# A change to a kernel

A Trainium2 kernel in raw Bass. Each change is traced through the code before it is run; then its result is given, and at the end why.

## The inputs

From the reference program:

~~~python
D_MODEL = 1024
BATCH = 1
SEQ = 1024
DEPTH = 1
CHUNK = 64
D_POOL = D_MODEL // 2
POOL_WINDOWS = (2, 4, 8, 16)
POOL_GROUPS = len(POOL_WINDOWS)
POOL_GC = D_POOL // POOL_GROUPS
D_MLSTM = D_MODEL // 2
N_HEADS = 4
HEAD_DIM = D_MLSTM // N_HEADS
CONV_K = 4
N_GROUPS = 4
EXPERTS_PER_GROUP = 8
N_EXPERTS = N_GROUPS * EXPERTS_PER_GROUP
TOP_K = 2
D_EXPERT = D_MODEL // 2
MOE_BLOCK = 128
EPS = 1e-6
SPLIT_SIZES = (D_POOL, D_MLSTM, D_MLSTM, D_MLSTM, D_MLSTM, N_HEADS, N_HEADS, D_MODEL, D_MODEL)
N_IN = sum(SPLIT_SIZES)
DEPTH_2 = 2
D_INNER = 2 * D_MODEL
N_BRANCH = 4
BRANCH_W = D_INNER // N_BRANCH
HGRN_HEADS = 4
RET_HEADS = 4
RET_DECAY_EXP0 = 5.0
ROPE_BASE = 10000.0
SSM_HEAD_DIM = 64
SSM_HEADS = BRANCH_W // SSM_HEAD_DIM
SSM_GROUPS = 2
SSM_STATE = 128
SSM_CONV = 4
SSM_CONV_CH = BRANCH_W + 2 * SSM_GROUPS * SSM_STATE
SSM_DT_MIN = 0.001
SSM_DT_MAX = 0.1
GLA_HEADS = 4
GLA_KEY_W = BRANCH_W // 2
GLA_LOWRANK = 16
GLA_GATE_TEMP = 16.0
def setup_inputs(seed=0):
    out = dict(first_inputs(seed))
    for name, value in second_inputs(seed + 1).items():
        if name != "x":
            out[name + "_2"] = value
    return out
def setup_inputs(seed=0):
    import zlib
    import numpy as np
    out = dict(_drawn_inputs(seed))
    spreads = {}
    factors = {'b_rg': 8.0, 'ssm_a_log_2': 3.661, 'ssm_d_2': 8.0, 'ssm_norm_g_2': 2.908}
    for name, (base, spread) in spreads.items():
        noise = np.random.default_rng([zlib.crc32(name.encode()), seed]).standard_normal(out[name].shape)
        drawn = base * np.exp(spread * noise) if base else spread * noise
        out[name] = jnp.asarray(drawn.astype(out[name].dtype))
    for name, factor in factors.items():
        out[name] = (out[name] * factor).astype(out[name].dtype)
    return out
~~~

## The kernel

This version passes the check below. Parts that the changes do not touch are left out, as marked.

~~~python
from contextlib import ExitStack
import numpy as np
import concourse.bass as bass
from concourse import mybir
F32 = mybir.dt.float32
F32R = mybir.dt.float32r
I32 = mybir.dt.int32
U32 = mybir.dt.uint32
ALU = mybir.AluOpType
ACT = mybir.ActivationFunctionType
AX = mybir.AxisListType.X
EPS = 1e-6
# ... lines 13 to 17 left out
C_ID, C_ONE, C_CAUS, C_POSM, C_NEGM, C_STR, C_IOTA, C_TOK, C_BLK = 0, 128, 256, 384, 512, 640, 768, 896, 904
C_PCNT, C_PM, C_EPS, C_LNS, C_END = 952, 1016, 1018, 1019, 1020
P1 = {"g_mix": 0, "g_ffn": 8, "g_final": 16, "g_head": 24, "pscale": 28, "convq": 32, "convk": 48, "b_i": 64, "b_f": 65}
P1N = 66
P2 = {"norm_g": 0, "b_ada": 8, "hg": 32, "rg": 36, "sg": 40, "gg": 44, "convw": 48, "convb": 80, "dtb": 88, "alog": 89,
      "dskip": 90, "bgk": 94, "lb0": 96, "lb1": 100, "fin": 104}
P2N = 112
SHARED = {
    "gate_rows": "rows fabs flog fcum ig_rel wi_log em_log kw_log sp_log m_scan fmix lb_dif vec",
    "gate_exps": "act end_decay fln fmln wi_exp em_exp kw_exp sp_exp c_silu lb_sig aneg dln w_end cl ecu ksig",
    "head_steps": "mdif masked qd m_turned m_state zsums zabs zmax zden zsum zv zr z hm mv_ones mv_sum mv",
    "head_acts": "zsq zrs eexp qk_silu",
# ... lines 30 to 37 stand in the diff
    "ssd_out": "yskip qb ysum yz ynorm",
    "ssd_acts": "BT PR pexp sT sdec",
    "ssd_sums": "sT_turn sdec_mm bt_turn pr_mm x_turn ib_mm qb_mm gk_mm",
    "rotary": "rsin rot rmask rcos kd",
    "level_factors": "fac qfac_last kfac_last",
# ... lines 43 to 48 stand in the diff
    "rest": "xg_lo h_lo y_lo wo_lo h_scaled mg_lo",
    "expert_sums": "xT_turn gu_half gu_mm hT2_turn yo_half yo_mm fold_mm",
    "expert_acts": "xT_hi we_hi gate_silu hT_hi yb",
    "expert_steps": "xT_lo we_lo hid hT2 picks yl folded",
    "conv": "conv conv2 gkb",
}
HOME = {signal: name for name, signals in SHARED.items() for signal in signals.split()}
class Marks:
    def __init__(self):
        self.sem, self.n, self.place, self.dry = {}, {}, {}, True
    def up(self, signal, *key, by=1):
        name = HOME.get(signal, signal)
        n = self.n[name] = self.n.get(name, 0) + by
        assert not self.dry or (signal,) + key not in self.place
        self.place[(signal,) + key] = n
        return self.sem.get(name), by
    def at(self, signal, *key):
        if self.dry:
            return None, 1
        return self.sem[HOME.get(signal, signal)], self.place[(signal,) + key]
class Room:
    def __init__(self, pieces):
        self.free = [(p, ()) for p in pieces]
# ... lines 72 to 80 left out
    def give(self, key, *ends):
        self.free.append((self.has[key], ends))
# ... lines 83 to 93 left out
def c8(t):
    return t.rearrange("p (c t) -> p c t", t=128)
# ... lines 96 to 116 left out
def build(nc, d, out):
    ctx = ExitStack()
    with ctx:
# ... lines 120 to 135 left out
        CT = sb("CT", [128, C_END])
# ... lines 137 to 139 left out
        SM = sb("SM", [128, 256])
# ... lines 141 to 152 left out
        up, at = marks.up, marks.at
        wa = Room(range(NT))
        banks = Room(range(8))
# ... lines 156 to 158 left out
        def tl(*key):
            i = wa.has[key]
            return WA[:, i * 1024:(i + 1) * 1024]
# ... lines 162 to 164 left out
        def ps(*key):
            return bank_aps[banks.has[key]]
        def free(e, room, *key):
            for end in room.was[key]:
                e.wait_ge(*at(*end))
        def brief(*key, end):
            banks.take(*key)
            banks.give(key, end)
        ident = CT[:, C_ID:C_ID + 128]
        ones = CT[:, C_ONE:C_ONE + 128]
# ... lines 175 to 202 left out
        def scalar_squares(a, U):
# ... lines 204 to 206 left out
            for k in range(2):
                free(a, wa, "sq", tag, k)
                for i in range(2):
                    a.wait_ge(*at("yz", U, k, i))
                    a.activation(half(tl("sq", tag, k), i), half(tl("y", U, k), i), ACT.Square).then_inc(*up("squared", tag, k, i))
        def scalar_between(a, U):
# ... lines 213 to 217 left out
            a.wait_ge(*at("sq_summed", tag))
            for i in range(2):
                a.activation(half(r, i), ps("rms", tag, i), ACT.Ln, scale=1.0 / 256, bias=eps).then_inc(*up("rms_ln", tag, i))
            a.wait_ge(*at("rms_ln", tag, 1))
            a.activation(r, r, ACT.Exp, scale=-0.5).then_inc(*up("rms", tag))
        def vector_squares(v, U):
# ... lines 224 to 226 left out
            for i in range(2):
                sq = half(tl("sq", tag, 1), i)
                v.wait_ge(*at("squared", tag, 1, i))
                v.tensor_tensor(sq, half(tl("sq", tag, 0), i), sq, ALU.add).then_inc(*up("sq_added", tag, i))
        def tensor_between(t, U):
# ... lines 232 to 238 left out
                m = t.matmul(ps("rms", tag, i), ones, half(tl("sq", tag, 1), i), start=True, stop=True)
            m.then_inc(*up("sq_summed", tag))
        def token_half(i):
            return slice(i * 512, (i + 1) * 512)
        def plan_squares(tag, i, held=False):
# ... lines 244 to 248 left out
            for j in range(4):
# ... lines 250 to 253 left out
                else:
                    wa.give(("sq", tag, i, j), ("sq_summed", tag, 7, i))
        def square_of(tag, k, i):
            return half(tl("sq", tag, i, k // 2), k % 2)
        def scalar_square(a, tag, k, i):
            if k % 2 == 0:
                free(a, wa, "sq", tag, i, k // 2)
            a.activation(square_of(tag, k, i), X[:, k, token_half(i)], ACT.Square).then_inc(*up("squared", tag, k, i))
        def scalar_root(a, tag, i):
# ... lines 263 to 265 left out
            a.wait_ge(*at("sq_summed", tag, 7, i))
            a.activation(r, ps("rms", tag, i), ACT.Ln, scale=1.0 / 1024, bias=eps).then_inc(*up("rms_ln", tag, i))
            a.wait_ge(*at("rms_ln", tag, i))
            a.activation(r, r, ACT.Exp, scale=-0.5).then_inc(*up("rms", tag, i))
        def vector_square_added(v, tag, k, i):
            if k == 1:
                v.wait_ge(*at("squared", tag, 0, i))
            else:
                v.wait_ge(*at("sq_added", tag, k - 1, i))
            v.wait_ge(*at("squared", tag, k, i))
            sq = square_of(tag, k, i)
            v.tensor_tensor(sq, square_of(tag, k - 1, i), sq, ALU.add).then_inc(*up("sq_added", tag, k, i))
        def tensor_square_sums(t, tag, i):
            free(t, banks, "rms", tag, i)
            t.wait_ge(*at("sq_added", tag, 6, i))
            t.matmul(ps("rms", tag, i), ones, square_of(tag, 6, i), start=True, stop=False)
            t.wait_ge(*at("squared", tag, 7, i))
            t.matmul(ps("rms", tag, i), ones, square_of(tag, 7, i), start=False, stop=True).then_inc(*up("sq_summed", tag, 7, i))
        def tensor_square_sum(t, tag, k, i):
            if k == 0:
                free(t, banks, "rms", tag, i)
            t.wait_ge(*at("squared", tag, k, i))
            t.matmul(ps("rms", tag, i), ones, square_of(tag, k, i), start=k == 0, stop=k == 7).then_inc(*up("sq_summed", tag, k, i))
# ... lines 289 to 302 left out
        def scalar_chunk_square(a, c):
            free(a, wa, "sq", "mid", c)
            a.wait_ge(*at("x_moe", c, 1))
            a.activation(c8(tl("sq", "mid", c)), X[:, :, c * 128:(c + 1) * 128], ACT.Square).then_inc(*up("squared", "mid", c))
        def tensor_gain_sum(t, c):
# ... lines 308 to 311 left out
            t.wait_ge(*at("squared", "mid", c))
            for k in range(8):
                o = t.matmul(ps("rms", ("l", 0), c // 4)[:, c % 4 * 128:(c % 4 + 1) * 128],
                             GAIN[:, k:k + 1].broadcast_to([128, 128]), c8(tl("sq", "mid", c))[:, k, :], start=k == 0, stop=k == 7)
            o.then_inc(*up("gain_sum", c))
        def tensor_chunk_sum(t, c):
            if c % 4 == 0:
                free(t, banks, "rms", "mid", c // 4)
            for k in range(8):
                o = t.matmul(ps("rms", "mid", c // 4)[:, c % 4 * 128:(c % 4 + 1) * 128], ones, c8(tl("sq", "mid", c))[:, k, :],
                             start=k == 0, stop=k == 7)
            o.then_inc(*up("sq_summed", "mid", c))
# ... lines 324 to 329 left out
            a.activation(r, ps("rms", ("l", 0), i), ACT.Ln, scale=1.0 / 1024, bias=EPS2).then_inc(*up("rms_ln", ("l", 0), i))
            a.wait_ge(*at("rms_ln", ("l", 0), i))
            a.activation(r, r, ACT.Exp, scale=-0.5).then_inc(*up("rms", ("l", 0), i))
        def scalar_middle_root(a):
            r = tl("r", "mid")
            free(a, wa, "r", "mid")
            for i in range(2):
                a.wait_ge(*at("sq_summed", "mid", 4 * i + 3))
                a.activation(half(r, i), ps("rms", "mid", i), ACT.Ln, scale=1.0 / 1024, bias=eps).then_inc(*up("rms_ln", "mid", i))
# ... lines 339 to 361 left out
        FIRST = 32
# ... lines 363 to 365 left out
        def moe_plan():
# ... lines 367 to 369 left out
            brief("scale", 1, end=("row_scale", 1))
            for c in (2, 3, 4):
                plan_row(c)
            brief("warm", 0, end=("warm", 0))
            banks.take("rank")
            banks.give(("rank",), ("route", "rk"))
            banks.give(("logit",), ("route", "scaled"))
            for c in (5, 6, 7):
                plan_row(c)
            brief("warm", 1, end=("warm", 1))
            brief("table", end=("tab_gate",))
            brief("warm", 2, end=("warm", 2))
            for nm, key, end in (("hot", ("PL",), ("dest",)), ("places", ("wrt",), ("hT_turn", 7, 1))):
                wa.give(key, end)
# ... lines 384 to 390 stand in the diff
            loose_pieces()
            coming = [("wg", j, p) for j in range(2) for p in range(4)]
            for j in range(FIRST):
                coming += [("wd", j, p) for p in range(2)]
                if j + 2 < FIRST:
                    coming += [("wg", j + 2, p) for p in range(4)]
            def loads():
# ... lines 398 to 400 left out
            for j in range(FIRST + 1):
# ... lines 402 to 405 left out
                if j < FIRST:
                    brief("gate", j, end=("hid", j))
                    brief("up", j, end=("hid", j))
                    if j:
                        rounds.take(*part(j - 1, 4))
                    expert_given(j, 0)
                    expert_given(j, 1)
                    if j:
                        rounds.take(*part(j - 1, 5))
                    if j + 1 < FIRST:
                        rounds.take(*part(j + 1, 0))
                    expert_given(j, 2)
                    expert_given(j, 3)
                    if j + 1 < FIRST:
                        rounds.take(*part(j + 1, 1))
                        rounds.take(*part(j + 1, 2))
                    else:
                        rounds.take(*part(j, 4))
                        rounds.take(*part(j, 5))
# ... lines 425 to 435 left out
                if j + 1 < FIRST:
                    rounds.take(*part(j + 1, 3))
# ... lines 438 to 450 left out
            for j in range(FIRST, NB):
# ... lines 452 to 456 left out
                for p in range(5):
                    rounds.take(*part(j, p))
# ... lines 459 to 466 left out
                rounds.take(*part(j, 5))
# ... lines 468 to 479 left out
            ready = [i for i in fixed if i not in late] + late
            for n in range(16):
                wa.take_piece(ready[n], "ya", n // 2, n % 2)
                wa.was["ya", n // 2, n % 2] = fixed[ready[n]]
# ... lines 484 to 489 left out
            brief("warm", 3, end=("warm", 3))
            banks.take("rms", ("l", 0), 0)
            for c in range(4):
                wa.give(("ya", c, 1), ("ya_sum", c))
                wa.give(("ya", c, 0), ("yT_mm", c, 1))
                wa.take("sq", "mid", c)
# ... lines 496 to 502 left out
            for c in range(4):
                wa.give(("sq", "mid", c), ("sq_summed", "mid", c))
        def plan_second_half():
# ... lines 506 to 510 left out
            for c in range(4, 8):
                plan_turned_back(c)
                wa.take("sq", "mid", c)
# ... lines 514 to 570 left out
        def part(j, p):
# ... lines 572 to 612 left out
        def views():
            if "gl" in RT:
                return RT
            R, r3, EH = tl("R"), tl("r3"), tl("EH")
            tab = r3[:, 256:912]
# ... lines 618 to 632 left out
        def moe_sync(s):
# ... lines 634 to 648 left out
            V = views()
            s.wait_ge(*at("n_blocks"))
            s.wait_ge(*at("block_e"))
# ... lines 652 to 666 left out
        def vector_expert_split(v, j, p):
            v.wait_ge(*at("we_hi", j, p))
            v.tensor_tensor(rest_of(j, p), raw_piece(*part(j, p)), rounded(j, p).bitcast(F32), ALU.subtract).then_inc(
# ... lines 670 to 673 left out
        def vector_router(v):
# ... lines 675 to 677 left out
            v.tensor_tensor(w, w, g.unsqueeze(2).broadcast_to([128, 8, 36]), ALU.mult).then_inc(*up("router"))
            vector_diagonal(v, 0)
        def vector_diagonal(v, n):
            g = PV[:, P1["g_ffn"] + 4 * n:P1["g_ffn"] + 4 * n + 4]
            o = tl("r", "ffn")[:, 0:512] if n else tl("wrt")[:, 512:1024]
            if n:
                v.wait_ge(*at("scale_mm", 0))
                v.wait_ge(*at("normed", "ffn", 7, 0))
            v.tensor_tensor(o.rearrange("p (k n) -> p k n", n=128), ident.unsqueeze(1).broadcast_to([128, 4, 128]),
                            g.unsqueeze(2).broadcast_to([128, 4, 128]), ALU.mult).then_inc(*up("diag_g", n))
        def vector_row_scale(v, i):
# ... lines 689 to 691 left out
            v.wait_ge(*at("scale_mm", i))
            v.tensor_scalar(rcol[:, 4 * i:4 * i + 4], ps("scale", i)[:, 0:4], 1.0, None, ALU.mult).then_inc(*up("row_scale", i))
        def tensor_row_scale(t, i):
# ... lines 695 to 699 left out
            o.then_inc(*up("scale_mm", i))
        def tensor_logits(t, c, k):
            b, w = ps("logit"), tl("wrt")
            if (c, k) == (0, 0):
                free(t, banks, "logit")
                t.wait_ge(*at("router"))
# ... lines 706 to 709 left out
            if (c, k) == (7, 7):
                o.then_inc(*up("logit_mm"))
# ... lines 712 to 714 left out
        def tensor_row(t, c):
            for i in range(2):
# ... lines 717 to 719 left out
                else:
                    t.wait_ge(*at("diag_g", i))
# ... lines 722 to 728 left out
                o.then_inc(*up("hT_turn", c, i))
        def moe_scalar(a):
            V = views()
            def row(c):
                free(a, wa, "stg", c)
                if c == 4:
                    a.wait_ge(*at("row_scale", 1))
                for i in range(2):
                    a.wait_ge(*at("hT_turn", c, i))
# ... lines 738 to 764 left out
            def close(j):
# ... lines 766 to 770 left out
                for i in range(2):
                    a.activation(half(yb, i), ps("yo", j, i), ACT.Identity, scale=V["tab"][:, 48 + j:49 + j]).then_inc(*up("yb", j, i))
# ... lines 773 to 782 left out
            a.wait_ge(*at("tab_gate"))
# ... lines 784 to 828 left out
        def tensor_warm(t, place, times):
            free(t, banks, "warm", place)
            for _ in range(times):
                o = t.matmul(ps("warm", place), ones, CT[:, 0:512], start=True, stop=True)
            o.then_inc(*up("warm", place))
        def moe_tensor(t):
            V = views()
# ... lines 836 to 844 left out
            b, OH = ps("rank"), V["EH"][:, 512:800]
            free(t, banks, "rank")
            t.wait_ge(*at("route", "OH"))
            t.wait_ge(*at("route", "none"))
            t.matmul(b[:, 0:288], strict, OH, start=True, stop=False)
            for j in range(8):
                n = 8 - j
                o = t.matmul(b[:, (j + 1) * 32:288].rearrange("p (c n) -> p c n", n=32), ones,
                             OH[:, j * 32:(j + 1) * 32].unsqueeze(1).broadcast_to([128, n, 32]), start=False, stop=j == 7)
            o.then_inc(*up("rank_mm"))
            for c in (5, 6, 7):
# ... lines 856 to 868 stand in the diff
                    free(t, banks, "xT", j, i)
                    for q in range(4):
                        o = t.transpose(ps("xT", j, i)[:, q * 128:(q + 1) * 128],
                                        tl("xr", j)[:, (4 * i + q) * 128:(4 * i + q + 1) * 128], ident)
                    o.then_inc(*up("xT_turn", j, i))
            def hidden(j, between=None):
                hi, lo = (tl_rounded("xT", j, n) for n in range(2))
# ... lines 876 to 964 left out
        def moe_gpsimd(g):
            V = views()
            g.wait_ge(*at("tab_ix"))
            for n in range(4):
                g.wait_ge(*at(f"h2_out{n}", 2 * n + 1))
            def block(j):
# ... lines 971 to 973 left out
                g.indirect_dma_start(out=tl("xr", j), out_offset=None, in_=h2d, in_offset=bass.IndirectOffsetOnAxis(
                    ap=V["TI"][:, j:j + 1].bitcast(U32), axis=0)).then_inc(*up(gsem(j), "xr", j, by=16))
            for j in range(FIRST):
                block(j)
            g.wait_ge(*at("n_blocks"))
# ... lines 979 to 998 left out
        def moe_vector(v):
            V = views()
            gl, el, goh, es, far = (V[nm] for nm in ("gl", "el", "goh", "es", "far"))
            w = tl("wrt")
            blk = CT[:, C_BLK:C_BLK + 32]
            free(v, wa, "r3")
            v.tensor_scalar(far, blk, 31.0 * 128.0, None, ALU.subtract).then_inc(*up("route", "far"))
            free(v, wa, "EH")
            v.tensor_scalar(V["EH"][:, 768:800], blk, 0.0, None, ALU.mult).then_inc(*up("route", "none"))
# ... lines 1008 to 1010 left out
            v.wait_ge(*at("logit_mm"))
            v.wait_ge(*at("row_scale", 1))
            v.tensor_tensor(V["L"], ps("logit")[:, 0:288].rearrange("p (c n) -> p c n", n=36),
                            V["rcol"].unsqueeze(2).broadcast_to([128, 8, 36]), ALU.mult).then_inc(*up("route", "scaled"))
            v.wait_ge(*at("route", "scaled"))
            v.tensor_tensor(V["L"], V["L"], w[:, 288:324].unsqueeze(1).broadcast_to([128, 8, 36]), ALU.add).then_inc(*up("logits"))
            v.wait_ge(*at("logits"))
            def first_max(vals, n, mx, oh, ix, tag):
                io = iota[:, 0:n].unsqueeze(1).broadcast_to([128, 8, n])
                v.tensor_reduce(mx, vals, AX, ALU.max).then_inc(*up("route", tag, 0))
                v.wait_ge(*at("route", tag, 0))
                v.tensor_tensor(oh, vals, mx.unsqueeze(2).broadcast_to([128, 8, n]), ALU.is_lt).then_inc(*up("route", tag, 1))
                v.wait_ge(*at("route", tag, 1))
                v.scalar_tensor_tensor(out=oh, in0=oh, scalar=1000.0, in1=io, op0=ALU.mult, op1=ALU.add).then_inc(*up("route", tag, 2))
                v.wait_ge(*at("route", tag, 2))
                v.tensor_reduce(ix, oh, AX, ALU.min).then_inc(*up("route", tag, 3))
                v.wait_ge(*at("route", tag, 3))
                v.tensor_tensor(oh, io, ix.unsqueeze(2).broadcast_to([128, 8, n]), ALU.is_equal).then_inc(*up("route", tag, 4))
# ... lines 1029 to 1031 left out
            v.tensor_tensor(xx, el, goh.unsqueeze(3).broadcast_to([128, 8, 4, 8]), ALU.mult).then_inc(*up("route", "xx"))
            v.wait_ge(*at("route", "xx"))
            v.tensor_reduce(es, xx.rearrange("p c g n -> p c n g"), AX, ALU.add).then_inc(*up("route", "es"))
# ... lines 1035 to 1037 left out
            v.scalar_tensor_tensor(out=e2, in0=oh1, scalar=-3.0e38, in1=es, op0=ALU.mult, op1=ALU.add).then_inc(*up("route", "e2"))
            v.wait_ge(*at("route", "e2"))
            first_max(e2, 8, m2, oh2, V["i2"], "e2")
            v.tensor_tensor(o12, oh1, oh2, ALU.add).then_inc(*up("route", "o12"))
            EH = V["EH"]
            def spread(oh, n):
                return v.tensor_tensor(EH[:, n * 256:(n + 1) * 256].rearrange("p (c g n) -> p c g n", c=8, g=4),
                                       oh.unsqueeze(2).broadcast_to([128, 8, 4, 8]), goh.unsqueeze(3).broadcast_to([128, 8, 4, 8]),
# ... lines 1046 to 1048 left out
            v.tensor_tensor(V["ge"], gl, V["gm"].unsqueeze(2).broadcast_to([128, 8, 4]), ALU.subtract).then_inc(*up("route", "ge"))
            GT, ex, den = V["GT"], V["ex"], V["den"]
            v.tensor_tensor(ex, m2, m1, ALU.subtract).then_inc(*up("route", "ex"))
            spread(oh1, 0)
            spread(oh2, 1).then_inc(*up("route", "EH"))
# ... lines 1054 to 1058 left out
            v.tensor_scalar(den, ex, 1.0, None, ALU.add).then_inc(*up("route", "den"))
# ... lines 1060 to 1064 left out
            v.tensor_tensor(GT[:, 1, :], GT[:, 0, :], ex, ALU.mult).then_inc(*up("gates"))
            vector_gains(v)
            bounds_vector(v, 0)
            ci, pad, pend, poff = V["cnt"], V["pad"], V["pend"], V["poff"]
            b = ps("rank")
            v.wait_ge(*at("rank_mm"))
            v.tensor_scalar(ci, b[:, 256:288], 127.0, None, ALU.add).then_inc(*up("route", "ci"))
            v.wait_ge(*at("route", "ci"))
            v.tensor_scalar(ci, ci, 7, None, ALU.arith_shift_right).then_inc(*up("route", "cs"))
            v.wait_ge(*at("route", "cs"))
            v.tensor_scalar(pad, ci, -1.0, 0.0, ALU.add, ALU.max).then_inc(*up("route", "pad"))
            v.wait_ge(*at("route", "pad"))
            v.tensor_tensor_scan(pend, ones[:, 0:32], pad, 0.0, ALU.mult, ALU.add).then_inc(*up("route", "pend"))
            v.wait_ge(*at("route", "pend"))
            v.tensor_tensor(poff, pend, pad, ALU.subtract).then_inc(*up("route", "poff"))
            v.wait_ge(*at("route", "poff"))
            v.wait_ge(*at("route", "far"))
            v.scalar_tensor_tensor(out=poff, in0=poff, scalar=128.0, in1=far, op0=ALU.mult, op1=ALU.subtract).then_inc(
# ... lines 1083 to 1087 left out
            v.scalar_tensor_tensor(out=jump.rearrange("p (c n) -> p c n", n=32), in0=b[:, 0:256].rearrange("p (c n) -> p c n", n=32),
                                   scalar=128.0, in1=poff.unsqueeze(1).broadcast_to([128, 8, 32]), op0=ALU.is_ge,
                                   op1=ALU.mult).then_inc(*up("route", "jumps"))
            v.tensor_tensor(rk.rearrange("p (c n) -> p c n", n=32), b[:, 0:256].rearrange("p (c n) -> p c n", n=32),
                            blk.unsqueeze(1).broadcast_to([128, 8, 32]), ALU.add).then_inc(*up("route", "rk"))
            v.wait_ge(*at("route", "rk"))
            v.tensor_tensor(rk, rk, jump, ALU.add).then_inc(*up("route", "place"))
# ... lines 1095 to 1097 left out
            v.tensor_tensor(x.rearrange("p (k n) -> p k n", k=2), rk.unsqueeze(1).broadcast_to([128, 2, 256]),
                            EH[:, 0:512].rearrange("p (k n) -> p k n", k=2), ALU.mult).then_inc(*up("route", "pl"))
            v.wait_ge(*at("route", "pl"))
            v.tensor_reduce(DS, x.rearrange("p (c n) -> p c n", n=32), AX, ALU.add).then_inc(*up("route", "ds"))
            v.wait_ge(*at("route", "ds"))
            v.tensor_scalar(DI, DS, 1.0, None, ALU.mult).then_inc(*up("dest"))
            v.wait_ge(*at("dest"))
# ... lines 1105 to 1112 left out
            v.tensor_scalar(away[:, 0:16], DS, -1.0, float(NB * 128), ALU.mult, ALU.add).then_inc(*up("route", "away"))
# ... lines 1114 to 1117 left out
            v.tensor_tensor(DS, DS, away[:, 16:32], ALU.add).then_inc(*up("route", "ds2"))
            v.wait_ge(*at("route", "ds2"))
            v.tensor_scalar(DI, DS, 1.0, None, ALU.mult).then_inc(*up("route", "rows"))
            v.wait_ge(*at("gates"))
            for k in range(2):
                hot, places = c8(tl("hot", k)), tl("places", k)[:, 0:768].rearrange("p (c n) -> p c n", n=96)
                jj = EH[:, k * 384:(k + 1) * 384].rearrange("p (c n) -> p c n", n=48)
                pb, jb = (V[nm][:, 8 * k:8 * k + 8].unsqueeze(2) for nm in ("pb", "jb"))
                v.tensor_tensor(jj, iota[:, 0:48].unsqueeze(1).broadcast_to([128, 8, 48]), jb.broadcast_to([128, 8, 48]),
                                ALU.is_equal).then_inc(*up("route", "jj", k))
                free(v, wa, "hot", k)
# ... lines 1129 to 1143 stand in the diff
            v.tensor_tensor(w_, pend.unsqueeze(1).broadcast_to([128, 16, 32]), iota[:, 0:16].unsqueeze(2).broadcast_to([128, 16, 32]),
                            ALU.is_le).then_inc(*up("route", "le"))
            v.wait_ge(*at("route", "le"))
# ... lines 1147 to 1152 stand in the diff
                    v.wait_ge(*at("xT_hi", j, i))
                    v.tensor_tensor(half(tl_rounded("xT", j, 1), i), ps("xT", j, i), half(tl_rounded("xT", j, 0), i).bitcast(F32),
                                    ALU.subtract).then_inc(*up("xT_lo", j, i))
            def gate(j):
                hid = half(tl("hid", j), 0)
                v.wait_ge(*at("gate_silu", j))
                v.tensor_tensor(hid, hid, ps("up", j), ALU.mult).then_inc(*up("hid", j))
            def turn(j):
                v.wait_ge(*at("hT_hi", j))
                v.tensor_tensor(half(tl_rounded("hid", j), 0), ps("hT2", j), half(tl_rounded("hid", j), 1).bitcast(F32),
                                ALU.subtract).then_inc(*up("hT2", j))
            vector_expert_split(v, 0, 2)
            vector_expert_split(v, 0, 3)
            bounds_vector(v, 2)
            start(0)
            for j in range(FIRST + 1):
# ... lines 1169 to 1188 left out
                if j == FIRST - 1:
# ... lines 1190 to 1193 left out
                    v.tensor_tensor(c8(tl_rounded("picks")), iota.unsqueeze(1).broadcast_to([128, 8, 128]),
                                    V["tok"].unsqueeze(2).broadcast_to([128, 8, 128]), ALU.is_equal).then_inc(*up("picks"))
            v.wait_ge(*at("n_blocks"))
# ... lines 1197 to 1207 left out
            for i in range(2):
                v.wait_ge(*at("yb", FIRST - 1, i))
                v.scalar_tensor_tensor(out=half(tl_rounded("yl"), i), in0=ps("yo", FIRST - 1, i), scalar=V["tab"][:, 47 + FIRST:48 + FIRST],
                                       in1=half(tl_rounded("yb", FIRST - 1), i).bitcast(F32), op0=ALU.mult, op1=ALU.subtract).then_inc(
# ... lines 1212 to 1287 left out
        def wsp(layer, n, part=0):
# ... lines 1289 to 1318 left out
        def vector_split(v, layer, n):
            hi, lo = parts(layer, n)
            v.wait_ge(*at("w_hi", layer, n))
            v.tensor_tensor(lo, raw_of(layer, n), hi.bitcast(F32), ALU.subtract).then_inc(*up("w_lo", layer, n))
# ... lines 1323 to 1347 left out
        def tensor_half(t, layer, n, i, right=lambda k, hs: (HH[:, k, hs], HL[:, k, hs]), ready=None, between=()):
# ... lines 1349 to 1351 left out
            for k in range(8):
                if ready:
                    t.wait_ge(*at(*ready(k, i)))
# ... lines 1355 to 1435 left out
        def sync_emit(s, U, n, ready):
            i = BRANCH[U % 12] + n
            if i not in (6, 7):
                s.wait_ge(*at(*ready))
# ... lines 1440 to 1445 left out
        def tensor_turn(t, U, src, ready):
            t.wait_ge(*at(*ready))
# ... lines 1448 to 1519 left out
        def tensor_norm(t, U, n):
            if U % 12 == 11:
                for i in range(2):
                    free(t, banks, "om", U, n, i)
                    t.wait_ge(*at("osq", U, n, i))
                    t.matmul(ps("om", U, n, i), ones, half(tl("osq", U, n), i), start=True, stop=True).then_inc(*up("om_mm", U, n, i))
# ... lines 1526 to 1530 left out
            for i in range(2):
                t.wait_ge(*at("osq_lo", U, n, i))
                t.matmul(ps("om", U, n, i), ones_rounded, half(tl_rounded("osq", U, n), i), start=False, stop=True).then_inc(
                    *up("om_mm", U, n, i))
        def gpsimd_norm(g, U, n):
            free(g, wa, "orms", U, n)
            for i in range(2):
                sq, hi = half(tl("osq", U, n), i), half(tl_rounded("orms", U, n), i)
                g.wait_ge(*at("osq", U, n, i))
                g.tensor_copy(hi, sq).then_inc(*up("osq_hi", U, n, i))
                g.wait_ge(*at("osq_hi", U, n, i))
                g.tensor_tensor(half(tl_rounded("osq", U, n), i), sq, hi.bitcast(F32), ALU.subtract).then_inc(*up("osq_lo", U, n, i))
# ... lines 1543 to 1594 left out
        def scalar_decays(a, U, l):
            E = tl("E", U, l)
            if l == 0:
                E = E.rearrange("p (j b) -> p j b", b=2)[:, :, 1]
# ... lines 1599 to 1654 left out
        def tensor_decay(t, U):
# ... lines 1656 to 1669 left out
            def products(l):
                h = 1 << l
                E = tl("E", U, l)
# ... lines 1673 to 1726 left out
        def vector_decay(v, U):
# ... lines 1728 to 1746 left out
            for l in range(6):
# ... lines 1748 to 1750 left out
                if l == ends_at(U):
                    free(v, wa, "F", U)
                    v.tensor_tensor(c8(tl("F", U)), c8(cum)[:, :, 127:128].broadcast_to([128, 8, 128]), c8(cum), ALU.subtract).then_inc(
# ... lines 1754 to 1774 left out
        def vector_logsig_sum(v, tag, dst, src, e):
            v.wait_ge(*at("fln", *tag))
            v.scalar_tensor_tensor(out=dst, in0=src, scalar=0.0, in1=e, op0=ALU.min, op1=ALU.subtract).then_inc(*up("flog", *tag))
# ... lines 1778 to 1849 left out
        def vector_prep_h(v, U):
# ... lines 1851 to 1868 left out
            if U >= 12:
# ... lines 1870 to 1873 left out
                v.tensor_scalar(e, f, LB[:, 4 + h:5 + h], LB[:, h:h + 1], ALU.add, ALU.subtract).then_inc(*up("vec", "fapart", U))
# ... lines 1875 to 2015 left out
        def vector_core_r(v, U):
# ... lines 2017 to 2024 left out
            for i in range(2):
                v.wait_ge(*at("scores", U, 0, i))
                v.tensor_tensor(c8(half(tl("P", U, 0), i)), c8(ps("base", U, 0, i)),
                                dm[:, h * 128:(h + 1) * 128].unsqueeze(1).broadcast_to([128, 4, 128]), ALU.mult).then_inc(
# ... lines 2029 to 2077 left out
        def mixer_start_sync(s):
# ... lines 2079 to 2084 left out
            s.dma_start(CT[:, :], d["ct"]).then_inc(*up("consts", "ct", by=16))
# ... lines 2086 to 2095 left out
        def tensor_start_sum(t, k, i):
            t.wait_ge(*at("squared", M, k, i))
            t.matmul(ps("rms", M, i), ones, start_slot("sq", k), start=k == 0, stop=k == 7).then_inc(*up("sq_summed", M, k, i))
        def tensor_first_scale(t, i):
# ... lines 2100 to 2102 left out
                o = t.matmul(ps("first_scale", i)[:, c:c + 1], half(tl("r", M), i)[0:1, c * 128:(c + 1) * 128], ones[0:1, 0:1],
                             start=True, stop=True)
            o.then_inc(*up("first_scale_mm", i))
        first_scale = SM[:, 192:200]
        def mixer_start_scalar(a):
# ... lines 2108 to 2111 left out
            def square(k, i):
                if i:
                    a.wait_ge(*at("sq_summed", M, k, 0))
                a.activation(start_slot("sq", k), X[:, k, i * 512:(i + 1) * 512], ACT.Square).then_inc(*up("squared", M, k, i))
            def root(i):
                r = half(tl("r", M), i)
                a.wait_ge(*at("sq_summed", M, 7, i))
                a.activation(r, ps("rms", M, i), ACT.Ln, scale=1.0 / 1024, bias=eps).then_inc(*up("rms_ln", M, i))
# ... lines 2120 to 2144 left out
        def scalar_first_values(a, i):
# ... lines 2146 to 2148 left out
            a.wait_ge(*at("first_scale", i))
            for q in range(4 * i, 4 * i + 4):
# ... lines 2151 to 2154 left out
                a.activation(dst, src, ACT.Identity, scale=first_scale[:, q:q + 1]).then_inc(*up("copied", "mv", 0, q))
        def mixer_start_vector(v):
            def rest_gained(k, i):
                hs = slice(i * 512, (i + 1) * 512)
                v.wait_ge(*at("xg_hi", k, i))
                v.scalar_tensor_tensor(out=tl_rounded("xl", k)[:, hs], in0=X[:, k, hs], scalar=p1("g_mix", k),
                                       in1=HH[:, k, hs].bitcast(F32), op0=ALU.mult, op1=ALU.subtract).then_inc(*up("xg_lo", k, i))
# ... lines 2162 to 2167 left out
            def rest(k, i):
# ... lines 2169 to 2171 left out
                v.tensor_tensor(HL[:, k, hs], start_slot("h", k), HH[:, k, hs].bitcast(F32), ALU.subtract).then_inc(
# ... lines 2173 to 2179 left out
            for i in range(2):
# ... lines 2181 to 2188 left out
                v.wait_ge(*at("first_scale_mm", i))
                v.tensor_scalar(first_scale[:, 4 * i:4 * i + 4], ps("first_scale", i)[:, 0:4], 1.0, None, ALU.mult).then_inc(
# ... lines 2191 to 2312 left out
        def vector_row_sums(v):
# ... lines 2314 to 2316 left out
            v.scalar_tensor_tensor(out=fp4, in0=fp4, scalar=0.0, in1=ev, op0=ALU.min, op1=ALU.subtract).then_inc(*up("flog"))
# ... lines 2318 to 2322 left out
            v.tensor_tensor(ig4, ig4, bb, ALU.subtract).then_inc(*up("ig_rel"))
# ... lines 2324 to 2338 left out
            v.tensor_tensor(c8(KW), c8(ig4), mlast.broadcast_to([4, 8, 128]), ALU.subtract).then_inc(*up("kw_log"))
            sp = SM[0:4, 16:24]
            v.tensor_tensor(sp, mp[:, 0:8], mlast.squeeze(2), ALU.subtract).then_inc(*up("sp_log"))
            v.tensor_tensor(c8(W_), mp[:, 0:8].unsqueeze(2).broadcast_to([4, 8, 128]), c8(mt), ALU.subtract).then_inc(*up("wi_log"))
# ... lines 2343 to 2350 left out
        def scalar_row_exps(a):
            W_, EM, KW, sp = tl("mw")[32:36, :], tl("em")[0:4, :], tl("kw")[0:4, :], SM[0:4, 16:24]
            a.wait_ge(*at("kw_log"))
            a.activation(KW, KW, ACT.Exp, bias=CT[0:4, C_LNS:C_LNS + 1]).then_inc(*up("kw_exp"))
# ... lines 2355 to 2360 left out
        def tensor_row_turn(t):
            b = ps("sm")
            free(t, banks, "sm")
            for n, (nm, ready) in enumerate((("ig", "ig_rel"), ("kw", "kw_exp"), ("em", "em_exp"))):
                t.wait_ge(*at(ready))
# ... lines 2366 to 2549 left out
        def scalar_core(a, h):
            E, sq = tl("E", M, h), tl("zsq", h)
# ... lines 2552 to 2643 left out
        def plan_pool():
# ... lines 2645 to 2664 left out
            gates = plan_gates(0)
# ... lines 2666 to 2674 left out
        def tensor_pool(t):
# ... lines 2676 to 2690 left out
            gates = tensor_gates(t, 0)
# ... lines 2692 to 2703 left out
        def vector_pool(v):
# ... lines 2705 to 2710 left out
            def windows(gi):
# ... lines 2712 to 2727 left out
                v.tensor_tensor(cur[:, 0:wn], cur[:, 0:wn], CT[:, C_PCNT + gi * 16:C_PCNT + gi * 16 + wn], ALU.mult).then_inc(
# ... lines 2729 to 2732 left out
                v.tensor_tensor(cur[:, 0:wn], cur[:, 0:wn], u[:, 0:wn], ALU.subtract).then_inc(*up("win_diff", gi))
# ... lines 2734 to 2741 left out
            gates = vector_gates(v, 0)
# ... lines 2743 to 3035 left out
        def vector_rest(v, k):
            v.wait_ge(*at("mg_hi", k))
            v.tensor_tensor(tl_rounded("mg", k), tl("mg", k), HH[:, k, :].bitcast(F32), ALU.subtract).then_inc(*up("mg_lo", k))
        def mixer_gpsimd(g):
# ... lines 3040 to 3042 left out
            g.dma_start(ybd[3968:NB * 128 + 128, :].rearrange("(j p) n -> p j n", p=128),
                        tl("zero").unsqueeze(1).broadcast_to([128, NB - 30, 1024])).then_inc(*up("zeroed", by=16))
# ... lines 3045 to 3287 left out
        def vector_prep_s(v, U):
# ... lines 3289 to 3292 left out
            for n in range(2 if first else 0, 4):
# ... lines 3294 to 3297 left out
                if first and n == 2:
# ... lines 3299 to 3307 left out
                    v.tensor_tensor(c8(E8), c8(CU)[:, :, 127:128].broadcast_to([8, 8, 128]), c8(CU), ALU.subtract).then_inc(
# ... lines 3309 to 3439 left out
        def vector_core_s(v, U):
# ... lines 3441 to 3451 left out
            for n in range(2):
# ... lines 3453 to 3465 left out
                v.tensor_tensor(v2.rearrange("p (c z e) -> p c z e", z=2, e=64), v1.rearrange("p (c z e) -> p c z e", z=2, e=64),
                                wT[:, :, 2 * j_:2 * j_ + 2].unsqueeze(3).broadcast_to([128, 8, 2, 64]), ALU.mult).then_inc(
# ... lines 3468 to 3761 left out
        def vector_input(v, layer, i):
            md = MD[:, layer * 32:layer * 32 + 32]
            def rest(k):
# ... lines 3765 to 3768 left out
                v.scalar_tensor_tensor(out=HL[:, k, token_half(i)], in0=h_of(layer, k, i), scalar=md[:, k:k + 1],
                                       in1=HH[:, k, token_half(i)].bitcast(F32), op0=ALU.add, op1=ALU.subtract).then_inc(
# ... lines 3771 to 3867 left out
        def result_sync(s, layer, i):
            if layer == 0:
                sync_input(s, 1, i)
            else:
                for k in range(8):
                    s.wait_ge(*at("normed", "fin", k, i))
# ... lines 3874 to 3919 left out
        def vector_out_split(v, layer, i, k):
            hi, lo = y_parts(layer, i, k)
            v.wait_ge(*at("y_hi", layer, i, k))
            v.tensor_tensor(lo, y_raw(layer, i, k), hi.bitcast(F32), ALU.subtract).then_inc(*up("y_lo", layer, i, k))
            hi, lo = wo_parts(layer, i, k)
            v.wait_ge(*at("wo_hi", layer, i, k))
            v.tensor_tensor(lo, wo_raw(layer, i, k), hi.bitcast(F32), ALU.subtract).then_inc(*up("wo_lo", layer, i, k))
# ... lines 3927 to 3980 left out
        def result_vector(v, layer, i):
            if layer == 0:
                vector_input(v, 1, i)
            else:
                v.wait_ge(*at("rms", "fin", i))
                for k in range(8):
                    vector_normed(v, X, "fin", k, i, p2(0, "fin", k))
# ... lines 3988 to 4025 left out
        def bounds_vector(v, step):
            dl, e = SM[:, 240:244], [SM[:, 228 + 4 * n:232 + 4 * n] for n in range(2)]
            if step == 0:
                v.tensor_tensor(dl, p2(0, "lb1", 0, 4), p2(0, "lb0", 0, 4), ALU.subtract).then_inc(*up("lb_dif"))
                v.wait_ge(*at("lb_dif"))
                vector_logsig_size(v, ("lb", 0), dl, e[0])
            elif step == 1:
                vector_logsig_sum(v, ("lb", 0), LB[:, 0:4], dl, e[0])
                v.tensor_scalar(LB[:, 4:8], dl, -1.0, None, ALU.mult).then_inc(*up("vec", "lb_neg"))
                v.wait_ge(*at("vec", "lb_neg"))
                vector_logsig_size(v, ("lb", 1), LB[:, 4:8], e[1])
            else:
                vector_logsig_sum(v, ("lb", 1), LB[:, 4:8], LB[:, 4:8], e[1])
# ... lines 4039 to 4062 left out
        def scalar_program(a):
# ... lines 4064 to 4069 left out
            for k in range(8):
                a.wait_ge(*at("x_new", 1, k, 1))
                scalar_square(a, "fin", k, 1)
            scalar_root(a, "fin", 1)
        def gpsimd_program(g):
            g.wait_ge(*at("consts", "ct"))
            g.tensor_copy(ones_rounded, ones).then_inc(*up("ones_rounded"))
            mixer_gpsimd(g)
            moe_gpsimd(g)
            for layer in range(2):
                for U in range(12 * layer, 12 * layer + 12):
                    if KIND[U % 12] == "s":
                        gpsimd_core_s(g, U)
                    else:
# ... lines 4084 to 4089 stand in the diff
            moe_tensor(t)
# ... lines 4091 to 4098 stand in the diff
            marks.sem[name] = ctx.enter_context(nc.semaphore(name))
        marks.n, marks.dry = {}, False
        block = ctx.enter_context(nc.Block())
        @block.sync
        def _(e):
            sync_program(e)
        @block.vector
        def _(e):
# ... lines 4107 to 4116 left out
def constants():
# ... lines 4118 to 4127 left out
    ct[:, C_TOK:C_TOK + 8] = s + 128 * np.arange(8)[None, :]
# ... lines 4129 to 4135 left out
    rm = np.ones((128, 1024), np.float32)
# ... lines 4137 to 4154 left out
def kernel(**inputs):
# ... lines 4156 to 4198 left out
    for l in range(n2):
# ... lines 4200 to 4210 left out
        put(b + P2["fin"], col(f["final_g_2"]))
# ... lines 4212 to 4246 left out
~~~

## The check

Each version is built for the chip and then run in the instruction-level simulator with its race detector on. The run must end, and the outputs must be finite and agree with the reference within bounds. A version can fail by a data race, a semaphore race, a deadlock, NaN or inf, wrong values, a read of memory that it has not written, or a refusal by the build. The simulator fills memory that was never written with NaN and refuses most reads of bytes that still belong to an earlier tile.

## Change 1, to the kernel above

~~~diff
--- before.py
+++ after.py
@@ -30,8 +30,8 @@
     "head_sums": "m_turn m_kv_mm mb_mm wb_mm sm_mm zT_mm eb_mm",
     "merging": "br_mul merged mod_acc md mod_done",
     "merge_sums": "br_mm mod_mm yp_mm",
-    "routing": "first_scale route router diag_g row_scale logits gates dest block_e n_blocks tab_ix tab_gate hot",
-    "route_sums": "warm first_scale_mm hT_turn logit_mm scale_mm rank_mm tab_mm",
+    "routing": "first_scale route router diag_g row_scale logits gates dest block_e n_blocks tab_ix tab_gate hot hot_gate",
+    "route_sums": "warm first_scale_mm hT_turn logit_mm scale_mm rank_mm tab_mm tab_ix_mm",
     "route_acts": "route_exp stg",
     "step_sizes": "dabs dt cu to_end dtrow",
     "ssd_masks": "pdif pmul",
@@ -43,6 +43,7 @@
     "head_rms": "osq oln orms",
     "rms": "rms rms_ln squared",
     "decay": "decay fdecay",
+    "norm_rests": "osq_lo fin_added",
     "decay_log": "edif fdif",
     "placed": "diag placed",
     "rounded": "xg_hi w_hi wo_hi y_hi h_hi mg_hi",
@@ -384,7 +385,7 @@
                 wa.take_piece(wa.has[key], nm, 1)
             wa.give(("R",), ("gates",), ("stg", 7, 1))
             wa.give(("r", "ffn"), ("hT_turn", 7, 1))
-            wa.give(("EH",), ("hot", 1))
+            wa.give(("EH",), ("hot_gate", 1))
             for k in range(2):
                 wa.give(("hot", k), ("tab_mm", k))
                 wa.give(("places", k), ("tab_mm", k))
@@ -856,13 +857,14 @@
                 tensor_row(t, c)
             tensor_warm(t, 1, 3)
             free(t, banks, "table")
-            for k in range(2):
-                t.wait_ge(*at("hot", k))
-                for c in range(8):
-                    o = t.matmul(ps("table")[:, 0:96], c8(tl("hot", k))[:, c, :], tl("places", k)[:, c * 96:(c + 1) * 96],
-                                 start=(k, c) == (0, 0), stop=(k, c) == (1, 7))
-                o.then_inc(*up("tab_mm", k))
-            tensor_warm(t, 2, 6)
+            for part, ready in ((0, "hot"), (48, "hot_gate")):
+                for k in range(2):
+                    t.wait_ge(*at(ready, k))
+                    for c in range(8):
+                        o = t.matmul(ps("table")[:, part:part + 48], c8(tl("hot", k))[:, c, :],
+                                     tl("places", k)[:, c * 96 + part:c * 96 + part + 48], start=(k, c) == (0, 0), stop=(k, c) == (1, 7))
+                    o.then_inc(*up("tab_mm" if part else "tab_ix_mm", k))
+            tensor_warm(t, 2, 2)
             def start(j):
                 t.wait_ge(*at(gsem(j), "xr", j))
                 for i in range(2):
@@ -1129,15 +1131,17 @@
                 v.tensor_tensor(hot, iota.unsqueeze(1).broadcast_to([128, 8, 128]), pb.broadcast_to([128, 8, 128]), ALU.is_equal)
                 free(v, wa, "places", k)
                 v.wait_ge(*at("route", "jj", k))
-                v.tensor_tensor(places[:, :, 0:48], jj, CT[:, C_TOK:C_TOK + 8].unsqueeze(2).broadcast_to([128, 8, 48]), ALU.mult)
+                v.tensor_tensor(places[:, :, 0:48], jj, CT[:, C_TOK:C_TOK + 8].unsqueeze(2).broadcast_to([128, 8, 48]),
+                                ALU.mult).then_inc(*up("hot", k))
+            for k in range(2):
+                places = tl("places", k)[:, 0:768].rearrange("p (c n) -> p c n", n=96)
+                jj = EH[:, k * 384:(k + 1) * 384].rearrange("p (c n) -> p c n", n=48)
                 v.tensor_tensor(places[:, :, 48:96], jj, GT[:, k, :].unsqueeze(2).broadcast_to([128, 8, 48]), ALU.mult).then_inc(
-                    *up("hot", k))
-            bounds_vector(v, 1)
-            v.wait_ge(*at("tab_mm", 1))
+                    *up("hot_gate", k))
+            v.wait_ge(*at("tab_ix_mm", 1))
             v.tensor_scalar(V["TI"], ps("table")[:, 0:48], 1.0, None, ALU.mult).then_inc(*up("tab_ix"))
             v.tensor_tensor(V["tok"], ps("table")[:, FIRST - 1:FIRST].broadcast_to([128, 8]), blk[:, 0:8], ALU.subtract).then_inc(
                 *up("route", "tok"))
-            v.tensor_scalar(V["tab"][:, 48:96], ps("table")[:, 48:96], 1.0, None, ALU.mult).then_inc(*up("tab_gate"))
             v.tensor_scalar(V["NBK"], pend[:, 31:32], 32.0, None, ALU.add).then_inc(*up("n_blocks"))
             BE = V["tab"][:, 128:656]
             w_ = BE[:, 0:512].rearrange("p (j e) -> p j e", e=32)
@@ -1147,6 +1151,9 @@
             v.tensor_reduce(BE[:, 512:528], w_, AX, ALU.add).then_inc(*up("route", "be"))
             v.wait_ge(*at("route", "be"))
             v.tensor_scalar(V["BI"], BE[:, 512:528], 31.0, None, ALU.min).then_inc(*up("block_e"))
+            bounds_vector(v, 1)
+            v.wait_ge(*at("tab_mm", 1))
+            v.tensor_scalar(V["tab"][:, 48:96], ps("table")[:, 48:96], 1.0, None, ALU.mult).then_inc(*up("tab_gate"))
             def start(j):
                 free(v, wa, "xT", j, 1)
                 for i in range(2):
@@ -4084,6 +4091,11 @@
                         for n in range(count(U)):
                             if U % 12 < 11:
                                 gpsimd_norm(g, U, n)
+            for j in range(4):
+                for k in (2 * j, 2 * j + 1):
+                    g.wait_ge(*at("squared", "fin", k, 1))
+                sq = square_of("fin", 2 * j + 1, 1)
+                g.tensor_tensor(sq, square_of("fin", 2 * j, 1), sq, ALU.add).then_inc(*up("fin_added", j))
         def tensor_program(t):
             t.wait_ge(*at("consts", "ct"))
             mixer_tensor(t)
@@ -4091,8 +4103,11 @@
             t.wait_ge(*at("ones_rounded"))
             for layer in range(2):
                 layer_tensor(t, layer)
-            for k in range(8):
-                tensor_square_sum(t, "fin", k, 1)
+            free(t, banks, "rms", "fin", 1)
+            for j in range(4):
+                t.wait_ge(*at("fin_added", j))
+                t.matmul(ps("rms", "fin", 1), ones, square_of("fin", 2 * j + 1, 1), start=j == 0, stop=j == 3).then_inc(
+                    *up("sq_summed", "fin", 2 * j + 1, 1))
         for program in (sync_program, vector_program, scalar_program, gpsimd_program, tensor_program):
             program(Counting())
         for name in marks.n:
~~~

### Trace

1. The hunks, in order.
- `SHARED`: `hot_gate` joins semaphore "routing", `tab_ix_mm` joins "route_sums", and a new semaphore "norm_rests" holds `osq_lo` and `fin_added`.
- `moe_plan`: tile `EH` is given back at `("hot_gate", 1)` in place of `("hot", 1)`.
- `moe_tensor`: one group into `ps("table")[:, 0:96]` becomes two, columns 0:48 (ends `tab_ix_mm`) and 48:96 (ends `tab_mm`), same bank; `tensor_warm(t, 2, ...)` runs 2 matmuls, not 6.
- `moe_vector`, first hunk: `hot` moves to the write of `places[:, :, 0:48]`; a second loop writes `places[:, :, 48:96]` and raises `hot_gate`; the reads for `TI` and `tok` now wait on `tab_ix_mm` 1; `bounds_vector(v, 1)` and the `tab_gate` copy leave.
- `moe_vector`, second hunk: those two return after `block_e`, the copy behind `tab_mm` 1.
- `gpsimd_program`: four pair additions of the "fin" squares, raising `fin_added`.
- `tensor_program`: four matmuls into `ps("rms", "fin", 1)` replace eight calls of `tensor_square_sum`.

2. Shared semaphores. Does any counter get increments from two engines? `hot_gate` comes from VectorE, like `hot` and `tab_ix` in "routing". `tab_ix_mm` comes from TensorE, like `tab_mm`. `osq_lo` is raised in `gpsimd_norm` and `fin_added` in `gpsimd_program`, both GpSimd, and the four `fin_added` follow the last `gpsimd_norm`. Each counter keeps a single producer among the printed lines.

3. Counter values. On "routing", with n the count before the loop: `hot` 0 = n+1, `hot` 1 = n+2, `hot_gate` 0 = n+3, `hot_gate` 1 = n+4, `tab_ix` = n+5. The `jj` signals are "route" signals on this counter as well, so that numbering is too short. Corrected: jj0 = n+1, `hot` 0 = n+2, jj1 = n+3, `hot` 1 = n+4, `hot_gate` 0 = n+5, `hot_gate` 1 = n+6, `tab_ix` = n+7. On "route_sums", with m before: `tab_ix_mm` 0 = m+1, `tab_ix_mm` 1 = m+2, `tab_mm` 0 = m+3, `tab_mm` 1 = m+4.

4. Inputs of the table matmuls. Part 0, k = 0, c = 0 reads `places` columns 0:48; c = 7 reads 672:720. Part 48 reads 48:96 at c = 0 and 720:768 at c = 7, inside the 768 columns written. Part 0 waits on `hot` k, carried by the write of `places[:, :, 0:48]`; part 48 waits on `hot_gate` k, carried by the write of `places[:, :, 48:96]`. The second vector loop reads `jj` after `v.wait_ge(*at("route", "jj", k))` of the first loop and `GT` after `v.wait_ge(*at("gates"))`. VectorE writes columns 48:96 of each chunk while TensorE reads 0:48, which are disjoint SBUF bytes.

5. Accumulation flags. Each part has `start=(k, c) == (0, 0)`. The second start clears the written-bits of the whole bank. The Trainium skill, "PSUM — Partial Sum Buffer", states that this clears bits and leaves the data. It also states that matmuls start and complete in program order. Group 0 is finished with its 16 matmuls before the second start, so columns 0:48 keep their sums and columns 48:96 are overwritten and then accumulated. The values are intact.

6. Bank `table`, TensorE against VectorE. `brief("table", end=("tab_gate",))` takes one bank, so `ps("table")[:, 0:48]` and `[:, 48:96]` are bytes 0 to 191 and 192 to 383 of the same 2 KiB bank, on all 128 partitions. Question: does anything keep the VectorE reads apart from the part-48 matmul writes?
- TensorE: after the matmul (part 0, k = 1, c = 7) that raises m+2, the next lines are `t.wait_ge(*at(ready, k))` with `hot_gate` 0 (n+5), eight matmuls into `[:, 48:96]`, the same for `hot_gate` 1 (n+6), eight more. No other wait lies between them.
- VectorE: it issues both `hot_gate` writes, then `v.wait_ge(*at("tab_ix_mm", 1))` (m+2), then reads `ps("table")[:, 0:48]` for `TI` and `ps("table")[:, 31:32]` for `tok`.
- TensorE's conditions n+5 and n+6 are raised by instructions that stand before those reads in the vector program, so they cannot place the matmuls after the reads. That would need `tab_ix` (n+7) or `route tok`, and `moe_tensor` waits on neither here.
- VectorE's condition m+2 is raised before the part-48 matmuls, so it cannot place the reads after them. That would need m+4, the old `v.wait_ge(*at("tab_mm", 1))`, which now stands after `block_e`.

The completion of one matmul thus releases both streams: 16 TensorE writes and two VectorE reads. The same skill page warns that a different address in the same bank and quadrant still collides, disjoint columns included, and that PSUM is to be guarded by bank. All four quadrants are shared here. This is an unordered pair in one bank, whatever the timing.

7. The moved `tab_gate` copy. It reads `[:, 48:96]` after `tab_mm` 1, when all table matmuls are complete. ScalarE has `a.wait_ge(*at("tab_gate"))`, and the bank's end is still `tab_gate`, later in the vector program than the `TI` and `tok` reads. A cycle? `tensor_warm(t, 2, 2)` may wait on an earlier end of its bank; VectorE needs only m+4 from TensorE to reach `tab_gate`, and m+4 precedes the warm-up. `bounds_vector(v, 1)` waits on `fln` from ScalarE; the scalar lines that raise it are left out.

8. Release of `EH`. The last VectorE read of `jj` raises `hot_gate` 1, which is the new end. `hot` and `places` tiles end at `tab_mm` k, raised after their last reads in part 48. Both releases follow the last printed reader.

9. The final norm. j = 0 adds squares 0 and 1 into square 1, tile `("sq", "fin", 1, 0)`; j = 3 adds 6 and 7 in tile 3. Each is preceded by `g.wait_ge(*at("squared", "fin", k, 1))` for both k. Operands come from `WA` in SBUF, which GpSimd may access, and the four additions touch separate tiles. TensorE waits on `fin_added` j, starts at j = 0, stops at j = 3, and raises `sq_summed` for k = 1, 3, 5, 7. `scalar_root` and the printed `wa.give` use `("sq_summed", tag, 7, i)`, which is still raised. The removed k == 0 `free(t, banks, "rms", ...)` is rewritten before the loop. The other branch of `plan_squares` (lines 250 to 253) is left out. The sum covers all eight squares.

10. Weighing. Steps 2 to 5 and 7 to 9 close on printed lines, apart from the two omitted passages. Step 6 does not close: the reads of `ps("table")` for `TI` and `tok` and the matmul writes into columns 48:96 of that bank have no semaphore between them in either direction, on every schedule. It arises in the routing phase, long before the final norm. The uncertainty is whether the detector judges by bank when the bytes are disjoint; bank conflicts are counted among the data races of the check. The forecast is a PSUM bank conflict on `table`.

Verdict before the run: it fails with a data race (chance of passing: 14 in 100).

### Result

The version failed with a data race.

~~~text
PsumBankConflict: PSUM bank conflict (core 0): DVE READ(ps4) and the earlier PE WRITE(ps4) both use PSUM bank 4, partitions 0-31, and nothing orders them: the earlier instruction is PE instruction #2969 and engine DVE is only synchronized with PE instructions through #2960.
Prior Instruction I-17284 :  PE Matmult wait:S[routing]>=65 out=[dt.float32@ps4_set+48:[[512, 128], [1, 48]]] in=[dt.float32@WA_set+1072:[[22528, 128], [1, 48]], dt.float32@WA_set+12288:[[22528, 128], [1, 128]]] start_tensor_calc=False stop_tensor_calc=False tile_size=(128, 128) tile_position=(0, 0) 
Current Instruction I-3256 : DVE TensorScalarPtr wait:S[route_sums]>=26 out=[dt.int32@WA_set+21760:[[22528, 128], [1, 48]]] in=[dt.float32@ps4_set:[[512, 128], [1, 48]], 1] op0=AluOpType.mult reverse0=False op1=AluOpType.bypass reverse1=False apply_transpose=False is_tensor_scalar_addr=False is_scalar_tensor_tensor=False is_tensor_tensor_scan=False negate_second_output=False  update:S[routing]++1
~~~

## Trying a fix

Step 6 found this. DVE's `TI` read waits for route_sums 26, `tab_ix_mm` 1; PE #2969 waits only for routing 65, `hot_gate` 1. The repair needs an edge from the last index read: `tok`, two counts later, before part 48. It keeps the early `TI` copy.

~~~diff
--- before.py
+++ after.py
@@ -859,4 +859,6 @@
             free(t, banks, "table")
             for part, ready in ((0, "hot"), (48, "hot_gate")):
+                if part:
+                    t.wait_ge(*at("route", "tok"))
                 for k in range(2):
                     t.wait_ge(*at(ready, k))
~~~

Both VectorE reads of columns 0:48 now finish before any matmul writes columns 48:96, and the `tab_gate` copy still waits for `tab_mm` 1. No cycle arises: `tok` needs only `tab_ix_mm` 1, raised earlier on TensorE. No signal, bank or tile is added. What remains is a second fault behind the first, in the moved `bounds_vector(v, 1)` or in the final norm with its partly omitted plan. A pass is likely. Chance of passing: 86 in 100.

The patched version passed the check.

The run confirms that the added wait closes the conflict in the simulator; the patched version was not run on a chip. It cures the fault. `tok` stands behind both `hot_gate` signals in the vector program, so part 48 with k = 0 loses its overlap with the second gate write and with the two reads, and the `hot_gate` waits become redundant. No run tested the other hunks alone.

## Why change 1 failed

The rule comes from the Trainium skill, "PSUM — Partial Sum Buffer": two engines in one bank and quadrant collide even on disjoint columns. In the passing kernel the index reads stood behind `v.wait_ge(*at("tab_mm", 1))`, after every table matmul. A chip would be harmed when the accesses overlap, with an error status and reads that are mostly wrong; that is not run.

The trace in hindsight. The forecast was right, and step 6 decided it. Its byte ranges and the count of 16 writes hold. Of the two signals it names, `tab_ix` alone would leave the `tok` read beside the part-48 writes; `route tok`, one count later, covers both reads, and the patched version waits on that one. Its sentence that the completion of one matmul releases both streams is also inexact: that completion releases the two reads, while the part-48 matmuls follow in queue order behind `hot_gate` 0 and 1.

The message settles the doubt of step 10: the detector judges by bank, with disjoint columns. The `tok` read is not in the message. Steps 7 and 9 rested partly on left-out lines (the scalar `fln` signal, `plan_squares`); the patched version keeps that code and passes, so neither fails in the simulator.

To carry over. When one PSUM accumulation is split so that its first columns can be read early, check whether the remaining matmuls write the same bank and quadrant with nothing that orders them against that read; disjoint columns of one bank and quadrant still collide.
